# A change to a kernel

A Trainium2 kernel in raw Bass for eight cores. Each change is traced through the code before it is run; then its result is given, and at the end why.

## The inputs

From the reference program:

~~~python
D_MODEL = 1024
BATCH = 1
SEQ = 512
DEPTH = 1
MEM_LEN = 256
N_BRANCH = 3
CONV_WIDTH = D_MODEL // 2
CONV_TAPS = 3
SSM_WIDTH = D_MODEL // 2
SSM_GROUP = 16
SSM_GROUPS = SSM_WIDTH // SSM_GROUP
SSM_STATE = 64
XATTN_HEADS = 4
XATTN_HEAD_DIM = 128
XATTN_WIDTH = XATTN_HEADS * XATTN_HEAD_DIM
D_FF = 4 * D_MODEL
GATE_COLS = N_BRANCH * D_MODEL
IN_COLS = GATE_COLS + 3 * CONV_WIDTH + SSM_WIDTH + XATTN_WIDTH
ALPHA = (2.0 * DEPTH) ** 0.25
BETA = (8.0 * DEPTH) ** -0.25
LN_EPS = 1e-5
DT_MIN = 1e-3
DT_MAX = 1e-1
kernel_name = "hybrid_gated_conv_s5_xattn_deepnorm"
~~~

The reference program's inputs, by name, type and shape, before any split over the cores:

~~~text
x: float32 [1, 512, 1024]
mem: float32 [1, 256, 1024]
w_in: float32 [1, 1024, 5632]
b_gate: float32 [1, 3072]
conv_w: float32 [1, 3, 512]
w_conv_out: float32 [1, 512, 1024]
ssm_lam_re: float32 [1, 32, 64]
ssm_lam_im: float32 [1, 32, 64]
ssm_log_dt: float32 [1, 32]
ssm_b_re: float32 [1, 32, 64, 16]
ssm_b_im: float32 [1, 32, 64, 16]
ssm_c_re: float32 [1, 32, 16, 64]
ssm_c_im: float32 [1, 32, 16, 64]
ssm_d: float32 [1, 512]
w_glu: float32 [1, 512, 2048]
w_kv: float32 [1, 1024, 1024]
w_xattn_out: float32 [1, 512, 1024]
w_out: float32 [1, 1024, 1024]
ln1_g: float32 [1, 1024]
ln1_b: float32 [1, 1024]
w_up: float32 [1, 1024, 4096]
b_up: float32 [1, 4096]
w_down: float32 [1, 4096, 1024]
b_down: float32 [1, 1024]
ln2_g: float32 [1, 1024]
ln2_b: float32 [1, 1024]
~~~

## The kernel

This version passes the check below. Parts that the changes do not touch are left out, as marked.

~~~python
import math
from collections import namedtuple
from contextlib import ExitStack
import numpy as np
import concourse.bass as bass
from concourse import mybir
F32 = mybir.dt.float32
F32R = mybir.dt.float32r
I32 = mybir.dt.int32
ALU = mybir.AluOpType
ACT = mybir.ActivationFunctionType
AX = mybir.AxisListType
CORES = 8
P = 128
S, D, M = 512, 1024, 256
OWN = S // CORES
PREFIX = S - OWN
HALF = D // 2
KD = D // P
CW = D // 2
CB = CW // P
HEADS = CB
MT = M // P
GCH, NST = 16, 64
PAIRS = CW // GCH // 2
BP = PAIRS // CB
CHUNK = P
CHUNKS = S // CHUNK
LAST0 = 3 * CHUNK
OWN0 = PREFIX
D_FF = 4 * D
FP = D_FF // D
ALPHA = 2.0 ** 0.25
EPS = 1e-5
SCALE = float(P) ** -0.5
GATE_COLS = 3 * D
CONV_COL, U_COL, Q_COL = GATE_COLS, GATE_COLS + 3 * CW, GATE_COLS + 4 * CW
UNIT = 2048
SLOTS = 10
PARTS = [("x0", 1), ("u0", 1), ("x1", 1), ("u1", 1), ("ch", 4), ("g0", 4), ("g1", 4), ("bq", 4), ("mem", 1), ("kv", 4),
         ("g2", 4), ("conv", 2), ("xo", 2), ("glub", 2), ("glua", 2), ("out", 4), ("up", 4 * FP), ("down", 4 * FP)]
FIRST = {}
N_UNITS = 0
for _name, _n in PARTS:
    FIRST[_name] = N_UNITS
    N_UNITS += _n
U_ROOM, MEM_ROOM, KV_ROOM = SLOTS, SLOTS + 1, SLOTS + 3
ROOMS = {FIRST["glub"]: U_ROOM, FIRST["glua"]: MEM_ROOM, FIRST["glua"] + 1: MEM_ROOM + 1, FIRST["up"] + 4: KV_ROOM}
N_PLACES = SLOTS + len(ROOMS)
PLACE = []
# ... lines 51 to 54 left out
HALF_UNIT = UNIT // 2
UNDER_WAY = 3
FEW_UNDER_WAY = [*range(FIRST["g2"], FIRST["glub"]), *range(FIRST["up"] + 12, FIRST["down"] + 4)]
SPLIT_BUFS = 3
SPLIT_UNITS = [FIRST["u1"]] + [FIRST["ch"] + i for i in range(4)] + [FIRST["kv"] + i for i in range(4)]
N_DVE_HALVES = 2 * 5
BU_AT = 4
WARM = 3
DIRECT = [n for n in range(N_UNITS) if n not in SPLIT_UNITS + [FIRST["x0"], FIRST["x1"], FIRST["mem"]]]
def used(n):
    return DIRECT.index(n) + 1
def half_of(name, kt):
    if name == "u1":
        return kt // 2
    return 2 * SPLIT_UNITS.index(FIRST[name]) + kt
LAM_RE, LAM_IM, LOG_DT = 0, PAIRS, 2 * PAIRS
B_RE = 3 * PAIRS
B_IM = B_RE + PAIRS * GCH
D_SKIP = B_IM + PAIRS * GCH
TAPS = D_SKIP + CB
B_UP = TAPS + 3 * CB
N_PARAMS = B_UP + D_FF // P
B_DOWN, LN_ROWS = 6, 8
BIAS_GROUPS, BIAS_ROWS = 4, 8
GROUP = P // BIAS_GROUPS
PICK = 2 * 2 * OWN
UNREAD = {ACT.Exp: 41, ACT.Gelu_apprx_tanh: 42, ACT.Sigmoid: 43, ACT.Sqrt: 44}
MAGIC = 1.5 * 2.0 ** 23
LOG2E = 1.0 / math.log(2.0)
LN2_HI, LN2_LO = 0.693359375, math.log(2.0) - 0.693359375
TWO_PI_1 = 6.28125
TWO_PI_2 = round((2 * math.pi - TWO_PI_1) * 2 ** 19) / 2.0 ** 19
TWO_PI_3 = 2 * math.pi - TWO_PI_1 - TWO_PI_2
ANGLE_MAX = 1.0e5
TURN = 2 * 3.1415925
DT, MAG, ANG, TURNS, T1, T2, T3, T4, KR, KI, RDEN, A128R, A128I, A64R, A64I = range(15)
SIN, COS = range(2)
SEMAPHORES = """
    ident_ready steps_ready rates_in params_in c_in bias_in
    unit_used half_used hi_ready lo_ready kv_lo first_hi first_lo x_hi x_lo xo_ready mem_hi mem_lo
    u_out k_out k_T kT_out v_out bt_done bt_out uo_T uo_out e_done e_out m_done m_read acc_used
    c_out cz_ready cz_T conv_read z_ready bq_out bq_T bqT_out bu_done bu_read
    gates_out scores_done neg_max exps_done probs_ready probs_T pT_out o_done o_out
    states_ready y_done y_ready ys_ready gb_out merged m_T mT_out
    gain_done gain_out ln_stats ln_mixed var_ready sd_ready x1_ready x1_T x1T_out
    hpre_ready h_T relu_act h_ready result_ready
    angles sines bd_ready powers_ready mag_ready zeros_ready marks_ready pick_ready bias_hi bias_ready taps_done quarter_ready alpha_ready mixers_ready c_ready
    dve_chain pool_chain
""".split()
def build(nc, xu_in, xT_in, mem_in, units_in, halves_in, quarters_in, params_in, c_in, bias_in, out):
    with ExitStack() as stack:
        def sbuf(name, *dims, dt=F32):
            return stack.enter_context(nc.sbuf_tensor(name, [P, *dims], dt))
        def two_turns(first, then, n):
            with nc.sbuf_tensor(first, [P, n], F32R) as parts:
                pass
            return parts, sbuf(then, n)
        def part(region, at, *dims):
            n = int(np.prod(dims))
            flat = region[:, at:at + n]
            if len(dims) == 1:
                return flat
            names = "abcd"[:len(dims)]
            return flat.rearrange(f"p ({' '.join(names)}) -> p {' '.join(names)}", **dict(zip(names[1:], dims[1:])))
        KS = KD // 2
        W1 = PAIRS * (OWN + 1)
        N_DECAYS = 4 * W1
        ring = sbuf("ring", SLOTS, UNIT)
        x_parts, x_room = two_turns("x_parts", "x_room", N_DECAYS + 2 * KD * M)
        w_parts, split_room = two_turns("w_parts", "split_room", 2 * SPLIT_BUFS * HALF_UNIT)
        u_room = sbuf("u_room", CHUNKS * CW)
        x0_parts, kv_room = two_turns("x0_parts", "kv_room", 2 * MT * CW)
        mixers = sbuf("mixers", 2, P)
        powers = sbuf("powers", 2 * PAIRS * CHUNK)
# ... lines 129 to 142 left out
        small = sbuf("small", 64)
        alpha_I = sbuf("alpha_I", P)
        ps = stack.enter_context(nc.psum_tensor("ps", [P, 8, 512], F32))
        xh, xl = (part(x_parts, i * KS * S, KS, S) for i in range(2))
        x3h, x3l = (part(x_parts, 2 * KS * S + i * KS * P, KS, P) for i in range(2))
        E = [part(x_room, c * PAIRS * CHUNK, PAIRS, CHUNK) for c in range(2)]
# ... lines 149 to 154 left out
        w_hi = [part(w_parts, i * HALF_UNIT, HALF_UNIT) for i in range(SPLIT_BUFS)]
        w_lo = [part(w_parts, (SPLIT_BUFS + i) * HALF_UNIT, HALF_UNIT) for i in range(SPLIT_BUFS)]
# ... lines 157 to 164 left out
        C = part(split_room, next(late), 2, PAIRS, 2 * GCH)
# ... lines 166 to 179 left out
        angle = [part(x_room, 2 * KS * (S + P), PAIRS, CHUNK), pw[1]]
# ... lines 181 to 184 left out
        BT = part(bu_room, 0, 2, CB, P)
# ... lines 186 to 197 left out
        s = namedtuple("Semaphores", SEMAPHORES)(*[stack.enter_context(nc.semaphore(n)) for n in SEMAPHORES])
        def several(name, n):
            return [stack.enter_context(nc.semaphore(f"{name}{i}")) for i in range(n)]
        unit_in, first_in = several("unit_in", N_PLACES), several("first_in", 4)
        last_in, out_in = several("last_in", 5), several("out_in", 2)
        WARM_BANK = 7
        U_BANK, C_BANK, H_BANK, CZ_BANK, UO_BANK, BT_BANK = 0, 4, 5, 4, 0, (0, 1)
        E_BANK, M_BANK, BU_BANK, B_BANK, Q_BANK, BQT_BANK = (0, 1), (2, 4), 2, 6, 7, 0
        K_BANK, V_BANK, KT_BANK, S_BANK, PT_BANK, O_BANK = (1, 6), (7, 0), (1, 7), 0, 7, 0
        GATE_BANK, YA_BANK, Y_BANK, YC_BANK, GA_BANK, GB_BANK = (6, 5, 5), 2, 3, 4, 5, 1
        MT_BANK, OUT_BANK, GAIN_BANK, LN_BANK, X1T_BANK = 7, 6, (0, 3, 4, 0), (7, 1), 5
        UP_BANK, HT_BANK, DOWN_BANK = (0, 1, 3, 6), ((7, 5), (4, 0)), 2
        def bank(i):
            return ps[:, i, :]
        def states_of(first, n):
            return ps[:, first:first + 2, :].rearrange("p a n -> p (a n)").rearrange("p (q n) -> p q n", n=n)[:, 0:PAIRS, :]
        def bu_of(c):
            return ps[:, BU_BANK:BU_BANK + BP, c * CB * OWN:(c + 1) * CB * OWN].rearrange("p a (b t) -> p b a t", t=OWN)
        def by_pair(a):
            return a.rearrange("p (b a) t -> p b a t", a=BP)
        def raw_half(n, i):
            return places[PLACE[n]][:, i * HALF_UNIT:(i + 1) * HALF_UNIT]
        def first_x(kt):
            return raw_half(kt // 2, kt % 2)[:, 0:S]
        def first_w(kt):
            return raw_half(kt // 2, kt % 2)[:, S:S + CW]
        def first_x_cols(cols):
            return ring[:, 0:2, :].rearrange("p a (t n) -> p a t n", t=2)[:, :, :, cols]
        def by_load(a):
            return a.rearrange("p (a t) n -> p a t n", a=2)
        def raw_kts(n, cols):
            return places[PLACE[n]].rearrange("p (t n) -> p t n", n=cols)
        def landed(engine, n):
            if n in (FIRST["x0"], FIRST["u0"]):
                for kt in range(KS):
                    engine.wait_ge(first_in[kt], 16)
            else:
                engine.wait_ge(unit_in[PLACE[n]], 16 * PLACE[2:n + 1].count(PLACE[n]))
        block = stack.enter_context(nc.Block())
        @block.tensor
        def _(pe):
            def unit(n):
                landed(pe, n)
                return places[PLACE[n]]
            def transpose(dst, src):
                return pe.transpose(dst, src, ident)
            def own_x(kt):
                return xo[:, kt, :]
            def mm3(dst, lhs, rhs, start, stop):
                pe.matmul(dst, lhs[0], rhs[0], start=start, stop=False)
                pe.matmul(dst, lhs[0], rhs[1], start=False, stop=False)
                return pe.matmul(dst, lhs[1], rhs[0], start=False, stop=stop)
            def split_half(i):
                if i < N_DVE_HALVES:
                    pe.wait_ge(s.lo_ready, i + 1)
                else:
                    pe.wait_ge(s.kv_lo, i - N_DVE_HALVES + 1)
                return w_hi[i % SPLIT_BUFS], w_lo[i % SPLIT_BUFS]
            def cut(parts, at):
                return [a[:, at] for a in parts]
            def halves(b, rows, w, start, stop):
                for h in range(2):
                    last = pe.matmul(ps[h * OWN:(h + 1) * OWN, b, :], rows, w[:, h * HALF:(h + 1) * HALF], start=start, stop=stop)
                return last
            def add_rows(b, row, start, stop):
                g, q = divmod(row // 2, 2)
                rows = slice(g * GROUP, g * GROUP + BIAS_ROWS)
                pick = picks[row >= 4][rows, q * P:(q + 1) * P]
                return pe.matmul(bank(b), pick, biases[rows], start=start, stop=stop)
            def stream(name, b, rows, kts, first=0, bias=None, start=True, end=True):
                if bias is not None:
                    add_rows(b, bias, True, False)
                for kt in range(kts):
                    n = FIRST[name] + first + kt // 2
                    if n == N_UNITS - 1 and kt % 2:
                        for i in range(2):
                            pe.wait_ge(last_in[3 + i], 16)
                            cols = slice(i * HALF // 2, (i + 1) * HALF // 2)
                            w = raw_half(n, 1)[:, i * HALF:(i + 1) * HALF]
                            for h in range(2):
                                last = pe.matmul(ps[h * OWN:(h + 1) * OWN, b, cols], rows(kt), w[:, h * HALF // 2:(h + 1) * HALF // 2],
                                                 start=False, stop=i == 1)
                        last.then_inc(s.unit_used, 1)
                        return last
                    if n >= N_UNITS - 2:
                        pe.wait_ge(last_in[kt - kts + 4], 16)
                        w = raw_half(n, kt % 2)
                    else:
                        w = unit(n)[:, (kt % 2) * D:(kt % 2 + 1) * D]
                    last = halves(b, rows(kt), w, kt == 0 and start and bias is None, kt == kts - 1 and end)
                    if kt % 2:
                        last.then_inc(s.unit_used, 1)
                return last
            pe.wait_ge(s.bd_ready, 1)
            for i in range(WARM):
                pe.matmul(ps[:, WARM_BANK, 0:2 * P], bd_room[:, 0:P], bd_room[:, 0:2 * P], start=True, stop=True)
            for kt in range(KS // 2):
                pe.wait_ge(first_in[kt], 16)
                x_rows, w = first_x(kt), first_w(kt)
                for a in range(CHUNKS):
                    pe.matmul(bank(U_BANK + a), x_rows[:, a * P:(a + 1) * P], w, start=kt == 0, stop=False)
            for kt in range(KS // 2):
                pe.wait_ge(s.first_lo, 2 * kt + 2)
                for a in range(CHUNKS):
                    last = mm3(bank(U_BANK + a), (x0h[:, kt, a * P:(a + 1) * P], x0l[:, kt, a * P:(a + 1) * P]),
                               cut(u0_parts, slice(kt * CW, (kt + 1) * CW)), False, False)
            last.then_inc(s.unit_used, 1)
            for kt in range(KS):
                if kt % 2 == 0:
                    pe.wait_ge(s.x_lo, kt // 2 + 1)
                    w = split_half(half_of("u1", kt))
                for a in range(CHUNKS):
                    last = mm3(bank(U_BANK + a), (xh[:, kt, a * P:(a + 1) * P], xl[:, kt, a * P:(a + 1) * P]),
                               cut(w, slice(kt % 2 * CW, (kt % 2 + 1) * CW)), False, kt == KS - 1)
                if kt % 2:
                    last.then_inc(s.half_used, 1)
            pe.wait_ge(s.x_lo, 3)
            for kt in range(KD):
                w = split_half(half_of("ch", kt))
                rows = (x3h[:, kt, :], x3l[:, kt, :]) if kt < KS else (xh[:, kt - KS, LAST0:], xl[:, kt - KS, LAST0:])
                for i, b in enumerate((C_BANK, H_BANK)):
                    last = mm3(bank(b), rows, cut(w, slice(i * CW, (i + 1) * CW)), kt == 0, kt == KD - 1)
                last.then_inc(s.half_used, 1)
            pe.wait_ge(s.ident_ready, 2)
            pe.wait_ge(s.xo_ready, 2)
            pe.wait_ge(s.pick_ready, 1)
            pe.wait_ge(s.bias_ready, 1)
            stream("g0", GATE_BANK[0], own_x, KD, bias=0)
            pe.wait_ge(s.cz_ready, 1)
# ... lines 327 to 359 left out
            for kt in range(KD):
# ... lines 361 to 366 left out
                if kt % 2:
                    last.then_inc(s.unit_used, 1)
            pe.wait_ge(s.bq_out, 2)
            pe.wait_ge(s.bt_out, 2)
            for i in range(4):
                last = transpose(ps[:, BQT_BANK, i * P:(i + 1) * P], bq_rows[:, i * P:(i + 1) * P])
            last.then_inc(s.bq_T, 1)
            pe.wait_ge(s.mem_lo, 2)
            pe.wait_ge(s.bqT_out, 1)
            for kt in range(KD):
                w = split_half(half_of("kv", kt))
                rows = (mem_h[:, kt, :], mem_l[:, kt, :])
                for mt in range(MT):
                    for i, b in enumerate((K_BANK, V_BANK)):
                        last = mm3(bank(b[mt]), cut(rows, slice(mt * P, (mt + 1) * P)), cut(w, slice(i * CW, (i + 1) * CW)),
                                   kt == 0, kt == KD - 1)
                last.then_inc(s.half_used, 1)
                if kt == BU_AT:
                    pe.wait_ge(s.m_read, CHUNKS - 1)
# ... lines 386 to 419 left out
            def read_out(first, end):
                for q in range(first, end):
                    b, at = divmod(q, BP)
                    dst = ps[at * 2 * GCH:(at + 1) * 2 * GCH, Y_BANK, b * OWN:(b + 1) * OWN]
                    pe.matmul(dst, C[:, 0, q, :], state_r[:, q, :], start=True, stop=False)
                    last = pe.matmul(dst, C[:, 1, q, :], state_i[:, q, :], start=False, stop=True)
                return last
# ... lines 427 to 441 left out
            def gain_rows(i):
                add_rows(GAIN_BANK[i], LN_ROWS + 2 * i, True, True).then_inc(s.gain_done, 1)
# ... lines 444 to 455 left out
            def tile_of(rows, kt):
                h, nb = divmod(kt, 4)
                return rows[:, nb * P + h * OWN:nb * P + (h + 1) * OWN]
            stream("out", OUT_BANK, lambda kt: tile_of(mT, kt), KD, start=False)
            add_rows(DOWN_BANK, B_DOWN, True, False)
            def mix_stats(n):
                pe.wait_ge(s.mixers_ready, 3)
                pe.matmul(ps[:, LN_BANK[n], 0:2], avg, eps, start=True, stop=False)
                pe.wait_ge(s.ln_stats, n + 1)
                pe.matmul(ps[:, LN_BANK[n], 0:2], avg, mv, start=False, stop=True)
                pe.matmul(ps[:, LN_BANK[n], 2:3], diff, mv[:, 0:1], start=True, stop=True).then_inc(s.ln_mixed, 1)
# ... lines 467 to 476 left out
            def turn_up(p):
                pe.wait_ge(s.hpre_ready, p + 1)
                if p >= 2:
                    pe.wait_ge(s.h_ready, p - 1)
                for i in range(4):
                    last = transpose(ps[:, HT_BANK[p % 2][i // 2], (i % 2) * P:(i % 2 + 1) * P], hpre[:, p % 2, i * P:(i + 1) * P])
                last.then_inc(s.h_T, 1)
            def up(p):
                stream("up", UP_BANK[p], lambda kt: tile_of(x1T, kt), KD, first=4 * p)
            def down(p):
                pe.wait_ge(s.h_ready, p + 1)
                return stream("down", DOWN_BANK, lambda kt: tile_of(hT[:, p], kt), KD, first=4 * p, start=False, end=p == FP - 1)
            up(0)
            for p in range(1, FP):
                up(p)
                turn_up(p - 1)
            down(0)
            turn_up(FP - 1)
            for p in range(1, FP):
                down(p)
            mix_stats(1)
        @block.sync
        def _(sp):
            def freed(n):
                if n in DIRECT:
                    sp.wait_ge(s.unit_used, used(n))
                if n in SPLIT_UNITS:
                    i = 2 * (SPLIT_UNITS.index(n) + 1)
                    sp.wait_ge(s.lo_ready if i <= N_DVE_HALVES else s.kv_lo, i if i <= N_DVE_HALVES else i - N_DVE_HALVES)
                if n in (FIRST["x0"], FIRST["u0"]):
                    sp.wait_ge(s.unit_used, used(FIRST["u0"]))
                if n in (FIRST["x0"], FIRST["u0"], FIRST["x1"]):
                    sp.wait_ge(s.xo_ready, 2)
                    sp.wait_ge(s.x_lo, 3)
                if n == FIRST["mem"]:
                    sp.wait_ge(s.mem_lo, 2)
            for kt in range(KS):
                sp.dma_start(raw_half(kt // 2, kt % 2), xu_in[kt]).then_inc(first_in[kt], 16)
            sp.dma_start(params[:, :B_RE], params_in[:, :B_RE]).then_inc(s.rates_in, 16)
            streamed = 0
            for n in range(2, N_UNITS):
                before = [i for i in range(n) if PLACE[i] == PLACE[n]]
                if before:
                    freed(before[-1])
                elif PLACE[n] == U_ROOM:
                    sp.wait_ge(s.acc_used, 1)
                elif PLACE[n] in (MEM_ROOM, MEM_ROOM + 1):
                    sp.wait_ge(s.half_used, 2 * len(SPLIT_UNITS))
                elif PLACE[n] == KV_ROOM:
                    sp.wait_ge(s.o_done, 1)
                if n == FIRST["x1"]:
                    src = xT_in
# ... lines 529 to 533 left out
                if n in FEW_UNDER_WAY:
                    landed(sp, n - UNDER_WAY)
                if n >= N_UNITS - 2:
                    if n == N_UNITS - 2:
                        for i in range(2):
                            sp.dma_start(raw_half(n, i), halves_in[i]).then_inc(last_in[i], 16)
                    else:
                        sp.dma_start(raw_half(n, 0), halves_in[2]).then_inc(last_in[2], 16)
                        for i in range(2):
                            sp.dma_start(raw_half(n, 1)[:, i * HALF:(i + 1) * HALF], quarters_in[i]).then_inc(last_in[3 + i], 16)
                else:
                    sp.dma_start(places[PLACE[n]], src).then_inc(unit_in[PLACE[n]], 16)
                if n == FIRST["u1"]:
                    sp.dma_start(params[:, B_RE:], params_in[:, B_RE:]).then_inc(s.params_in, 16)
            for i in range(2):
                sp.wait_ge(s.result_ready, i + 1)
                half = slice(i * HALF // 2, (i + 1) * HALF // 2)
                sp.dma_start(out[:, half], res[:, half]).then_inc(out_in[i], 16)
            for i in range(2):
                sp.wait_ge(out_in[i], 16)
        @block.gpsimd
        def _(pool):
            links = [0]
            def link(ins):
                ins.then_inc(s.pool_chain, 1)
                links[0] += 1
                pool.wait_ge(s.pool_chain, links[0])
            pool.memset(bd_room[:], 0.0).then_inc(s.bd_ready, 1)
            pool.memset(quarter[:, SIN:SIN + 1], 0.0).then_inc(s.quarter_ready, 1)
            pool.memset(quarter[:, COS:COS + 1], TURN / 4).then_inc(s.quarter_ready, 1)
            pool.memset(raw_bias, 0.0).then_inc(s.zeros_ready, 1)
            pool.wait_ge(s.zeros_ready, 1)
# ... lines 566 to 571 left out
            landed(pool, FIRST["x0"])
            pool.tensor_copy(by_load(xo[:, 0:KS, :]), first_x_cols(slice(OWN0, S))).then_inc(s.xo_ready, 1)
            landed(pool, FIRST["x1"])
            pool.tensor_copy(xo[:, KS:KD, :], raw_kts(FIRST["x1"], S)[:, :, OWN0:]).then_inc(s.xo_ready, 1)
            pool.wait_ge(s.ident_ready, 2)
            pool.tensor_scalar(alpha_I[:], ident, ALPHA, None, ALU.mult).then_inc(s.alpha_ready, 1)
            def spread(pick):
                pool.tensor_copy(pick.rearrange("p (a t) -> p a t", t=OWN), picked.unsqueeze(2).broadcast_to([P, 4, OWN])).then_inc(s.pick_ready, 1)
# ... lines 580 to 585 left out
            pool.memset(mags[:, :, 0:1], 0.0).then_inc(s.mag_ready, 1)
            pool.wait_ge(s.half_used, 2 * len(SPLIT_UNITS))
            link(pool.memset(C, 0.0))
            pool.wait_ge(s.c_in, 16)
            for c in range(2):
                for g in range(2):
                    h = slice(g * NST, (g + 1) * NST)
                    pool.tensor_copy(C[h, c, :, g * GCH:(g + 1) * GCH], c_in_rows[h, c]).then_inc(s.c_ready, 1)
            pool.wait_ge(s.c_ready, 4)
            for h in range(2):
                link(pool.tensor_tensor(avg[:, h * OWN:(h + 1) * OWN], ident[:, 0:OWN], ident[:, OWN:P], ALU.add))
            link(pool.tensor_scalar(avg, avg, 0.5, None, ALU.mult))
            pool.tensor_tensor(diff, ident, avg, ALU.subtract).then_inc(s.mixers_ready, 1)
            pool.memset(eps[:, 0:1], 0.0).then_inc(s.mixers_ready, 1)
            pool.memset(eps[:, 1:2], EPS).then_inc(s.mixers_ready, 1)
        @block.scalar
        def _(act):
            act.wait_ge(s.zeros_ready, 1)
            for g in range(BIAS_GROUPS):
                act.dma_start(raw_bias[g * GROUP:g * GROUP + BIAS_ROWS], bias_in[g]).then_inc(s.bias_in, 16)
            def copy(dst, src, done):
                act.activation(dst, src, ACT.Copy).then_inc(done, 1)
            def load_table(func):
                unread = UNREAD[func]
                act.activation(small[:, unread:unread + 1], ident[:, 0:1], func)
            def split_hi(first, end):
                for i in range(first, end):
                    n = SPLIT_UNITS[i // 2]
                    if i % 2 == 0:
                        landed(act, n)
                    if i >= SPLIT_BUFS:
                        act.wait_ge(s.half_used, i - SPLIT_BUFS + 1)
                    copy(w_hi[i % SPLIT_BUFS], raw_half(n, i % 2), s.hi_ready)
            for kt in range(KS // 2):
                act.wait_ge(first_in[KS // 2 + kt], 16)
                copy(x0h[:, kt, :], first_x(KS // 2 + kt), s.first_hi)
                copy(u0_parts[0][:, kt * CW:(kt + 1) * CW], first_w(KS // 2 + kt), s.first_hi)
            landed(act, FIRST["x1"])
            for i in range(2):
                copy(xh[:, 2 * i:2 * i + 2, :], raw_kts(FIRST["x1"], S)[:, 2 * i:2 * i + 2, :], s.x_hi)
                if i == 0:
                    split_hi(0, 1)
            split_hi(1, 2)
            copy(by_load(x3h), first_x_cols(slice(LAST0, S)), s.x_hi)
            act.wait_ge(s.unit_used, used(FIRST["u0"]))
            split_hi(2, N_DVE_HALVES)
            act.wait_ge(s.bias_in, 16 * BIAS_GROUPS)
            act.activation(biases[:], raw_bias, ACT.Copy, scale=-1.0).then_inc(s.bias_hi, 1)
            act.wait_ge(s.half_used, half_of("u1", KS - 1) + 1)
            act.wait_ge(s.bd_ready, 2)
            for a in range(CHUNKS - 1):
                copy(u[:, a, :], bank(U_BANK + a), s.u_out)
            copy(u[0:OWN, CHUNKS - 1, :], ps[0:OWN, U_BANK + CHUNKS - 1, :], s.u_out)
            copy(uOwn[OWN:P, :], ps[OWN:P, U_BANK + CHUNKS - 1, :], s.u_out)
            act.wait_ge(s.half_used, half_of("ch", KD - 1) + 1)
            copy(c_rows, bank(C_BANK), s.c_out)
            act.wait_ge(s.quarter_ready, 2)
            for i, (c, turns) in enumerate(((SIN, TURN), (COS, -TURN))):
                act.wait_ge(s.angles, i + 1)
                act.activation(phases[:, c], angle[c][:, :, 0:OWN + 1], ACT.Sin, bias=quarter[:, c:c + 1], scale=turns).then_inc(s.sines, 1)
                act.activation(late_phases[c], angle[c][:, :, OWN + 1:], ACT.Sin, bias=quarter[:, c:c + 1], scale=turns).then_inc(s.sines, 1)
            def gate(g):
                act.wait_ge(s.unit_used, used(FIRST[f"g{g}"] + 3))
                act.activation(sg[g], bank(GATE_BANK[g]), ACT.Sigmoid).then_inc(s.gates_out, 1)
            gate(0)
            gate(1)
            for e in range(2 * CB):
                c, b = divmod(e, CB)
                act.wait_ge(s.e_done, e + 1)
                copy(E[c][:, b * BP:(b + 1) * BP, :].rearrange("p q n -> p (q n)"), bank(E_BANK[e % 2]), s.e_out)
            for c in range(2):
                act.wait_ge(s.bt_done, c + 1)
                copy(BT[:, c].rearrange("p b n -> p (b n)"), bank(BT_BANK[c]), s.bt_out)
            act.wait_ge(s.unit_used, used(FIRST["bq"] + 3))
            copy(bq_rows[:, 0:CW // 2], ps[:, B_BANK, 0:CW // 2], s.bq_out)
            copy(bq_rows[:, CW // 2:CW], ps[:, Q_BANK, 0:CW // 2], s.bq_out)
            split_hi(N_DVE_HALVES, N_DVE_HALVES + 1)
            act.wait_ge(s.bq_T, 1)
            copy(bqT, bank(BQT_BANK), s.bqT_out)
            split_hi(N_DVE_HALVES + 1, N_DVE_HALVES + SPLIT_BUFS)
            split_hi(N_DVE_HALVES + SPLIT_BUFS, 2 * len(SPLIT_UNITS))
            act.wait_ge(s.half_used, 2 * len(SPLIT_UNITS))
            act.dma_start(c_in_rows, c_in).then_inc(s.c_in, 16)
            for mt in range(MT):
                copy(k_rows[:, mt, :], bank(K_BANK[mt]), s.k_out)
            for mt in range(MT):
                copy(v[:, mt, :], bank(V_BANK[mt]), s.v_out)
            act.wait_ge(s.k_T, 1)
            for i in range(2):
                copy(kT[:, 2 * i:2 * i + 2, :].rearrange("p h m -> p (h m)"), bank(KT_BANK[i]), s.kT_out)
            act.wait_ge(s.ident_ready, 2)
            load_table(ACT.Exp)
# ... lines 678 to 689 left out
            load_table(ACT.Sigmoid)
            act.wait_ge(s.unit_used, used(FIRST["glub"] + 1))
            act.activation(sg[3], bank(GB_BANK), ACT.Sigmoid).then_inc(s.gb_out, 1)
            def gain_copy(i):
                act.wait_ge(s.gain_done, i + 1)
                scale = 1.0 if i % 2 else -0.5
                act.activation(gains[:, i, :], bank(GAIN_BANK[i]), ACT.Copy, scale=scale).then_inc(s.gain_out, 1)
            gain_copy(0)
            gain_copy(1)
# ... lines 699 to 702 left out
            def sqrt_var(n):
                act.wait_ge(s.var_ready, n + 1)
                act.activation(sd, ve, ACT.Sqrt).then_inc(s.sd_ready, 1)
# ... lines 706 to 709 left out
            def copy_up(p):
                act.wait_ge(s.unit_used, used(FIRST["up"] + 4 * p + 3))
                if p >= 2:
                    act.wait_ge(s.h_T, p - 1)
                copy(hpre[:, p % 2, :], bank(UP_BANK[p]), s.hpre_ready)
            def relu_up(p):
                act.wait_ge(s.h_T, p + 1)
                if p:
                    act.wait_ge(s.h_ready, p)
                for nb in range(2):
                    for h in range(2):
                        at = nb * P + h * OWN
                        c = B_UP + p * KD + 4 * h + nb
                        act.activation(relu[:, at:at + OWN], ps[:, HT_BANK[p % 2][0], at:at + OWN], ACT.Relu,
                                       bias=params[:, c:c + 1]).then_inc(s.relu_act, 1)
# ... lines 725 to 731 left out
        def _(dve):
            links = [0]
            def link(ins):
                ins.then_inc(s.dve_chain, 1)
                links[0] += 1
                dve.wait_ge(s.dve_chain, links[0])
            def tt(dst, a, b, op):
                link(dve.tensor_tensor(dst, a, b, op))
            def sv(i):
                return sm[:, i, :]
            def vexp(dst, src):
                c, n, r, bits = sv(T1), sv(T2), sv(T3), smi[:]
                link(dve.tensor_scalar(c, src, -104.0, 89.0, ALU.max, ALU.min))
                link(dve.tensor_scalar(n, c, LOG2E, MAGIC, ALU.mult, ALU.add))
                link(dve.tensor_scalar(n, n, MAGIC, None, ALU.subtract))
                link(dve.scalar_tensor_tensor(r, n, -LN2_HI, c, ALU.mult, ALU.add))
                link(dve.scalar_tensor_tensor(r, n, -LN2_LO, r, ALU.mult, ALU.add))
                link(dve.tensor_scalar(n, n, -127.0, 128.0, ALU.max, ALU.min))
                link(dve.tensor_scalar(bits, n, 127.0, None, ALU.add))
                link(dve.tensor_scalar(bits, bits, 23, None, ALU.logical_shift_left))
                link(dve.tensor_scalar(c, r, 1.0 / math.factorial(7), None, ALU.mult))
                for k in (6, 5, 4, 3, 2, 1):
                    link(dve.scalar_tensor_tensor(c, c, 1.0 / math.factorial(k), r, ALU.add, ALU.mult))
                link(dve.scalar_tensor_tensor(dst, c, 1.0, bits.bitcast(F32), ALU.add, ALU.mult))
            lr, li, ld = (params[:, c:c + PAIRS] for c in (LAM_RE, LAM_IM, LOG_DT))
            for kt in range(KS // 2):
                dve.wait_ge(s.first_hi, 2 * kt + 1)
                dve.tensor_tensor(x0l[:, kt, :], first_x(KS // 2 + kt), x0h[:, kt, :].bitcast(F32), ALU.subtract).then_inc(s.first_lo, 1)
                dve.wait_ge(s.first_hi, 2 * kt + 2)
                cols = slice(kt * CW, (kt + 1) * CW)
                dve.tensor_tensor(u0_parts[1][:, cols], first_w(KS // 2 + kt), u0_parts[0][:, cols].bitcast(F32),
                                  ALU.subtract).then_inc(s.first_lo, 1)
            dve.wait_ge(s.rates_in, 16)
            vexp(sv(DT), ld)
            tt(sv(ANG), li, sv(DT), ALU.mult)
            link(dve.tensor_scalar(sv(ANG), sv(ANG), -ANGLE_MAX, ANGLE_MAX, ALU.max, ALU.min))
            link(dve.tensor_scalar(sv(T1), sv(ANG), 1.0 / (2 * math.pi), MAGIC, ALU.mult, ALU.add))
            link(dve.tensor_scalar(sv(T1), sv(T1), MAGIC, None, ALU.subtract))
            for piece in (TWO_PI_1, TWO_PI_2, TWO_PI_3):
                link(dve.scalar_tensor_tensor(sv(ANG), sv(T1), -piece, sv(ANG), ALU.mult, ALU.add))
            link(dve.tensor_scalar(sv(TURNS), sv(ANG), 1.0 / (2 * math.pi), None, ALU.mult))
            def split_lo(first, end, done=s.lo_ready):
                for i in range(first, end):
                    dve.wait_ge(s.hi_ready, i + 1)
                    dve.tensor_tensor(w_lo[i % SPLIT_BUFS], raw_half(SPLIT_UNITS[i // 2], i % 2), w_hi[i % SPLIT_BUFS].bitcast(F32),
                                      ALU.subtract).then_inc(done, 1)
            def split_kv(first, end):
                split_lo(N_DVE_HALVES + first, N_DVE_HALVES + end, s.kv_lo)
            for i in range(2):
                dve.wait_ge(s.x_hi, i + 1)
                dve.tensor_tensor(xl[:, 2 * i:2 * i + 2, :], raw_kts(FIRST["x1"], S)[:, 2 * i:2 * i + 2, :],
                                  xh[:, 2 * i:2 * i + 2, :].bitcast(F32), ALU.subtract).then_inc(s.x_lo, 1)
                split_lo(i, i + 1)
            dve.wait_ge(s.x_hi, 3)
            dve.tensor_tensor(by_load(x3l), first_x_cols(slice(LAST0, S)), by_load(x3h.bitcast(F32)), ALU.subtract).then_inc(s.x_lo, 1)
            dve.wait_ge(s.params_in, 16)
            dve.wait_ge(s.ident_ready, 2)
            dve.wait_ge(s.steps_ready, 1)
            table = [P, PAIRS, CHUNK]
            each_step = steps.unsqueeze(1).broadcast_to(table)
            tt(angle[SIN], each_step, sv(TURNS).unsqueeze(2).broadcast_to(table), ALU.mult)
            link(dve.tensor_scalar(angle[COS], angle[SIN], MAGIC, MAGIC, ALU.add, ALU.subtract))
            split_lo(2, 3)
            dve.tensor_tensor(angle[SIN], angle[SIN], angle[COS], ALU.subtract).then_inc(s.angles, 1)
            dve.wait_ge(s.angles, 1)
            dve.scalar_tensor_tensor(angle[COS], angle[SIN], -1.0, angle[SIN], ALU.mult, ALU.max).then_inc(s.angles, 1)
            split_lo(3, N_DVE_HALVES)
            marks = ident.rearrange("p (g j) -> p g j", g=BIAS_GROUPS)[:, :, 0:BIAS_ROWS]
            by_place = small[:, 48:48 + BIAS_ROWS]
            link(dve.tensor_reduce(by_place, marks.rearrange("p g j -> p j g"), axis=AX.X, op=ALU.add))
            by_part = by_place.rearrange("p (q t h) -> p q t h", q=2, t=2)
            for q in range(2):
                dve.tensor_tensor(picked[:, 2 * q:2 * q + 2], by_part[:, q, 0], by_part[:, q, 1], ALU.add).then_inc(s.marks_ready, 1)
            link(dve.tensor_reduce(is_lo, by_part[:, :, 1], axis=AX.XY, op=ALU.add))
            dve.wait_ge(s.bias_hi, 1)
            dve.scalar_tensor_tensor(biases[:], biases[:].bitcast(F32), is_lo, raw_bias, ALU.mult, ALU.add).then_inc(s.bias_ready, 1)
            dve.wait_ge(s.c_out, 1)
            dve.tensor_tensor(cz_rows, c_rows, bank(H_BANK), ALU.mult).then_inc(s.cz_ready, 1)
            tt(sv(T4), lr, sv(DT), ALU.mult)
            vexp(sv(MAG), sv(T4))
            link(dve.memset(pw[0][:, :, 0:1], 1.0))
            link(dve.tensor_copy(pw[0][:, :, 1], sv(MAG)))
            m = 1
            while m < CHUNK - 1:
                n = min(m, CHUNK - 1 - m)
                tt(pw[0][:, :, m + 1:m + n + 1], pw[0][:, :, 1:n + 1], pw[0][:, :, m:m + 1].broadcast_to([P, PAIRS, n]), ALU.mult)
                m += n
            dve.wait_ge(s.sines, 4)
            for c, out_c in ((SIN, 1), (COS, 0)):
                link(dve.tensor_tensor(pw[out_c][:, :, 0:OWN + 1], pw[0][:, :, 0:OWN + 1], phases[:, c], ALU.mult))
                link(dve.tensor_tensor(pw[out_c][:, :, OWN + 1:], pw[0][:, :, OWN + 1:], late_phases[c], ALU.mult))
            dve.memset(small[:, 40:41], 0.0).then_inc(s.powers_ready, 1)
            dve.wait_ge(s.cz_T, 1)
            czT = bank(CZ_BANK).rearrange("p (b t) -> p b t", t=P)
# ... lines 826 to 829 left out
            dve.tensor_copy(uT[:].rearrange("p b t -> p (b t)"), ps[:, UO_BANK, 0:CB * OWN]).then_inc(s.uo_out, 1)
            tt(sv(T1), lr, lr, ALU.mult)
            tt(sv(T2), li, li, ALU.mult)
            tt(sv(T1), sv(T1), sv(T2), ALU.add)
            link(dve.reciprocal(sv(RDEN), sv(T1)))
            ar, ai = (pw[c][:, :, 1] for c in range(2))
            link(dve.tensor_scalar(sv(T1), ar, -1.0, None, ALU.add))
            tt(sv(KR), sv(T1), lr, ALU.mult)
            tt(sv(T2), ai, li, ALU.mult)
# ... lines 839 to 869 left out
            for k in (1, 2):
                tt(cy[:, 1], cz[:, :, k:OWN + k], tap[k], ALU.mult)
                tt(cy[:, 0], cy[:, 0], cy[:, 1], ALU.add)
            dve.memset(small[:, 46:47], 0.0).then_inc(s.taps_done, 1)
            def split_mem():
                landed(dve, FIRST["mem"])
                dve.wait_ge(s.half_used, half_of("ch", KD - 1) + 1)
                for i in range(2):
                    at = slice(i * KS, (i + 1) * KS)
                    dve.tensor_copy(mem_h[:, at, :], raw_kts(FIRST["mem"], M)[:, at, :]).then_inc(s.mem_hi, 1)
                for i in range(2):
                    dve.wait_ge(s.mem_hi, i + 1)
                    at = slice(i * KS, (i + 1) * KS)
                    dve.tensor_tensor(mem_l[:, at, :], raw_kts(FIRST["mem"], M)[:, at, :], mem_h[:, at, :].bitcast(F32),
                                      ALU.subtract).then_inc(s.mem_lo, 1)
            dve.wait_ge(s.m_done, 1)
            mr, mi = (states_of(M_BANK[c], CHUNKS * GCH).rearrange("p q (a c) -> p q a c", c=GCH) for c in range(2))
# ... lines 887 to 928 left out
            def flat(a):
                return a.rearrange("p q t -> p (q t)")
# ... lines 931 to 938 left out
            dve.tensor_tensor(state_r, state_r, tmp64, ALU.subtract)
            dve.scalar_tensor_tensor(state_i, ti, -1.0, tr, ALU.mult, ALU.subtract).then_inc(s.states_ready, 1)
            dve.wait_ge(s.scores_done, 1)
            link(dve.tensor_reduce(rmax, bank(S_BANK).rearrange("p (a m) -> p a m", m=M), axis=AX.X, op=ALU.max))
            dve.tensor_scalar(nmax, rmax, -SCALE, None, ALU.mult).then_inc(s.neg_max, 1)
            dve.wait_ge(s.exps_done, 2)
            link(dve.reciprocal(rinv, rsum))
            link(dve.tensor_scalar(probs[:, 0, :], probs[:, 0, :], rinv[:, 0:1], None, ALU.mult))
            dve.tensor_scalar(probs[:, 1, :], probs[:, 1, :], rinv[:, 1:2], None, ALU.mult).then_inc(s.probs_ready, 1)
            dve.wait_ge(s.y_done, 1)
            for b in range(CB):
                dve.scalar_tensor_tensor(cy[:, 0, b, :], uT[:, b, :], params[:, D_SKIP + b:D_SKIP + b + 1],
                                         ps[:, Y_BANK, b * OWN:(b + 1) * OWN], ALU.mult, ALU.add).then_inc(s.y_ready, 1)
            m0, m1, m2 = (mm[:, i, :] for i in range(3))
            dve.wait_ge(s.unit_used, used(FIRST["conv"] + 1))
            dve.wait_ge(s.gates_out, 3)
            dve.wait_ge(s.y_done, 1)
            tt(m0, bank(YA_BANK), sg[0], ALU.mult)
            dve.wait_ge(s.unit_used, used(FIRST["xo"] + 1))
            tt(m1, bank(YC_BANK), sg[2], ALU.mult)
            tt(m0, m0, m1, ALU.add)
            dve.wait_ge(s.gb_out, 1)
            tt(m1, sg[1], sg[3], ALU.mult)
            dve.wait_ge(s.unit_used, used(FIRST["glua"] + 1))
            tt(m2, bank(GA_BANK), m1, ALU.mult)
            dve.tensor_tensor(m0, m0, m2, ALU.add).then_inc(s.merged, 1)
            def norm(n, row, gain, dst, done, pieces):
# ... lines 966 to 976 left out
                for i in range(pieces):
                    at = slice(i * HALF // pieces, (i + 1) * HALF // pieces)
                    dve.scalar_tensor_tensor(dst[:, at], dst[:, at], ry, gains[:, gain + 1, at], ALU.mult, ALU.add).then_inc(done, 1)
            dve.wait_ge(s.unit_used, used(FIRST["out"] + 3))
            dve.wait_ge(s.gain_out, 2)
            norm(0, bank(OUT_BANK), 0, x1, s.x1_ready, 2)
            for p in range(FP):
# ... lines 984 to 993 left out
                dve.tensor_tensor(hT[:, p, :], relu, relu, ALU.mult).then_inc(s.h_ready, 1)
            dve.wait_ge(s.unit_used, used(N_UNITS - 1))
            norm(1, bank(DOWN_BANK), 2, res, s.result_ready, 2)
def layout(x, mem, w_in, b_gate, conv_w, w_conv_out, ssm_lam_re, ssm_lam_im, ssm_log_dt, ssm_b_re, ssm_b_im, ssm_c_re,
           ssm_c_im, ssm_d, w_glu, w_kv, w_xattn_out, w_out, ln1_g, ln1_b, w_up, b_up, w_down, b_down, ln2_g, ln2_b):
    def k_units(w, per, cols):
        return w.reshape(-1, per, P, cols).transpose(0, 2, 1, 3).reshape(-1, P, UNIT)
    win = w_in[0]
# ... lines 1002 to 1009 left out
    def states(a):
        return a.reshape(PAIRS, 2, NST, -1).transpose(1, 2, 0, 3).reshape(P, -1)
# ... lines 1012 to 1031 left out
def program(nc, shapes):
    aps = {f"{name}_in": nc.dram_tensor(f"in_{name}", list(shape), F32, kind="ExternalInput").ap() for name, shape in shapes.items()}
    out = nc.dram_tensor("out", [P, HALF], F32, kind="ExternalOutput").ap()
    build(nc, **aps, out=out)
# ... lines 1036 to 1050 left out
~~~

## The check

Each version is built for the chip and then run in the instruction-level simulator with its race detector on. The run must end, and the outputs must be finite and agree with the reference within bounds. A version can fail by a data race, a semaphore race, a deadlock, NaN or inf, wrong values, a read of memory that it has not written, or a refusal by the build. The simulator fills memory that was never written with NaN and refuses most reads of bytes that still belong to an earlier tile.

## Change 1, to the kernel above

~~~diff
--- before.py
+++ after.py
@@ -91,7 +91,7 @@
 SIN, COS = range(2)
 SEMAPHORES = """
     ident_ready steps_ready rates_in params_in c_in bias_in
-    unit_used half_used hi_ready lo_ready kv_lo first_hi first_lo x_hi x_lo xo_ready mem_hi mem_lo
+    unit_used half_used hi_ready lo_ready kv_lo first_hi first_lo u1_hi u1_lo x_hi x_lo xo_ready mem_hi mem_lo
     u_out k_out k_T kT_out v_out bt_done bt_out uo_T uo_out e_done e_out m_done m_read acc_used
     c_out cz_ready cz_T conv_read z_ready bq_out bq_T bqT_out bu_done bu_read
     gates_out scores_done neg_max exps_done probs_ready probs_T pT_out o_done o_out
@@ -249,7 +249,7 @@
                 return pe.matmul(dst, lhs[1], rhs[0], start=False, stop=stop)
             def split_half(i):
                 if i < N_DVE_HALVES:
-                    pe.wait_ge(s.lo_ready, i + 1)
+                    pe.wait_ge(s.lo_ready, i)
                 else:
                     pe.wait_ge(s.kv_lo, i - N_DVE_HALVES + 1)
                 return w_hi[i % SPLIT_BUFS], w_lo[i % SPLIT_BUFS]
@@ -305,7 +305,13 @@
             for kt in range(KS):
                 if kt % 2 == 0:
                     pe.wait_ge(s.x_lo, kt // 2 + 1)
-                    w = split_half(half_of("u1", kt))
+                    if kt == 0:
+                        pe.wait_ge(s.u1_lo, 1)
+                        w = w_hi[0], w_lo[0]
+                    else:
+                        w = split_half(half_of("u1", kt))
+                if kt == 1:
+                    pe.wait_ge(s.u1_lo, 2)
                 for a in range(CHUNKS):
                     last = mm3(bank(U_BANK + a), (xh[:, kt, a * P:(a + 1) * P], xl[:, kt, a * P:(a + 1) * P]),
                                cut(w, slice(kt % 2 * CW, (kt % 2 + 1) * CW)), False, kt == KS - 1)
@@ -502,7 +508,9 @@
                     sp.wait_ge(s.unit_used, used(n))
                 if n in SPLIT_UNITS:
                     i = 2 * (SPLIT_UNITS.index(n) + 1)
-                    sp.wait_ge(s.lo_ready if i <= N_DVE_HALVES else s.kv_lo, i if i <= N_DVE_HALVES else i - N_DVE_HALVES)
+                    sp.wait_ge(s.lo_ready if i <= N_DVE_HALVES else s.kv_lo, i - 1 if i <= N_DVE_HALVES else i - N_DVE_HALVES)
+                if n == FIRST["u1"]:
+                    sp.wait_ge(s.u1_lo, 2)
                 if n in (FIRST["x0"], FIRST["u0"]):
                     sp.wait_ge(s.unit_used, used(FIRST["u0"]))
                 if n in (FIRST["x0"], FIRST["u0"], FIRST["x1"]):
@@ -623,8 +631,10 @@
             landed(act, FIRST["x1"])
             for i in range(2):
                 copy(xh[:, 2 * i:2 * i + 2, :], raw_kts(FIRST["x1"], S)[:, 2 * i:2 * i + 2, :], s.x_hi)
-                if i == 0:
-                    split_hi(0, 1)
+            landed(act, FIRST["u1"])
+            for i in range(2):
+                cols = slice(i * CW, (i + 1) * CW)
+                copy(w_hi[0][:, cols], raw_half(FIRST["u1"], 0)[:, cols], s.u1_hi)
             split_hi(1, 2)
             copy(by_load(x3h), first_x_cols(slice(LAST0, S)), s.x_hi)
             act.wait_ge(s.unit_used, used(FIRST["u0"]))
@@ -642,6 +652,8 @@
             act.wait_ge(s.quarter_ready, 2)
             for i, (c, turns) in enumerate(((SIN, TURN), (COS, -TURN))):
                 act.wait_ge(s.angles, i + 1)
+                if i == 0:
+                    act.activation(angle[COS], angle[SIN], ACT.Abs).then_inc(s.angles, 1)
                 act.activation(phases[:, c], angle[c][:, :, 0:OWN + 1], ACT.Sin, bias=quarter[:, c:c + 1], scale=turns).then_inc(s.sines, 1)
                 act.activation(late_phases[c], angle[c][:, :, OWN + 1:], ACT.Sin, bias=quarter[:, c:c + 1], scale=turns).then_inc(s.sines, 1)
             def gate(g):
@@ -763,16 +775,9 @@
                                   ALU.subtract).then_inc(s.first_lo, 1)
             dve.wait_ge(s.rates_in, 16)
             vexp(sv(DT), ld)
-            tt(sv(ANG), li, sv(DT), ALU.mult)
-            link(dve.tensor_scalar(sv(ANG), sv(ANG), -ANGLE_MAX, ANGLE_MAX, ALU.max, ALU.min))
-            link(dve.tensor_scalar(sv(T1), sv(ANG), 1.0 / (2 * math.pi), MAGIC, ALU.mult, ALU.add))
-            link(dve.tensor_scalar(sv(T1), sv(T1), MAGIC, None, ALU.subtract))
-            for piece in (TWO_PI_1, TWO_PI_2, TWO_PI_3):
-                link(dve.scalar_tensor_tensor(sv(ANG), sv(T1), -piece, sv(ANG), ALU.mult, ALU.add))
-            link(dve.tensor_scalar(sv(TURNS), sv(ANG), 1.0 / (2 * math.pi), None, ALU.mult))
             def split_lo(first, end, done=s.lo_ready):
                 for i in range(first, end):
-                    dve.wait_ge(s.hi_ready, i + 1)
+                    dve.wait_ge(s.hi_ready, i)
                     dve.tensor_tensor(w_lo[i % SPLIT_BUFS], raw_half(SPLIT_UNITS[i // 2], i % 2), w_hi[i % SPLIT_BUFS].bitcast(F32),
                                       ALU.subtract).then_inc(done, 1)
             def split_kv(first, end):
@@ -781,21 +786,33 @@
                 dve.wait_ge(s.x_hi, i + 1)
                 dve.tensor_tensor(xl[:, 2 * i:2 * i + 2, :], raw_kts(FIRST["x1"], S)[:, 2 * i:2 * i + 2, :],
                                   xh[:, 2 * i:2 * i + 2, :].bitcast(F32), ALU.subtract).then_inc(s.x_lo, 1)
-                split_lo(i, i + 1)
+                if i == 0:
+                    for j in range(2):
+                        dve.wait_ge(s.u1_hi, j + 1)
+                        cols = slice(j * CW, (j + 1) * CW)
+                        dve.tensor_tensor(w_lo[0][:, cols], raw_half(FIRST["u1"], 0)[:, cols], w_hi[0][:, cols].bitcast(F32),
+                                          ALU.subtract).then_inc(s.u1_lo, 1)
+                else:
+                    split_lo(1, 2)
             dve.wait_ge(s.x_hi, 3)
             dve.tensor_tensor(by_load(x3l), first_x_cols(slice(LAST0, S)), by_load(x3h.bitcast(F32)), ALU.subtract).then_inc(s.x_lo, 1)
             dve.wait_ge(s.params_in, 16)
             dve.wait_ge(s.ident_ready, 2)
             dve.wait_ge(s.steps_ready, 1)
+            tt(sv(ANG), li, sv(DT), ALU.mult)
+            link(dve.tensor_scalar(sv(ANG), sv(ANG), -ANGLE_MAX, ANGLE_MAX, ALU.max, ALU.min))
+            link(dve.tensor_scalar(sv(T1), sv(ANG), 1.0 / (2 * math.pi), MAGIC, ALU.mult, ALU.add))
+            link(dve.tensor_scalar(sv(T1), sv(T1), MAGIC, None, ALU.subtract))
+            for piece in (TWO_PI_1, TWO_PI_2, TWO_PI_3):
+                link(dve.scalar_tensor_tensor(sv(ANG), sv(T1), -piece, sv(ANG), ALU.mult, ALU.add))
+            link(dve.tensor_scalar(sv(TURNS), sv(ANG), 1.0 / (2 * math.pi), None, ALU.mult))
             table = [P, PAIRS, CHUNK]
             each_step = steps.unsqueeze(1).broadcast_to(table)
             tt(angle[SIN], each_step, sv(TURNS).unsqueeze(2).broadcast_to(table), ALU.mult)
+            split_lo(2, 4)
             link(dve.tensor_scalar(angle[COS], angle[SIN], MAGIC, MAGIC, ALU.add, ALU.subtract))
-            split_lo(2, 3)
+            split_lo(4, N_DVE_HALVES)
             dve.tensor_tensor(angle[SIN], angle[SIN], angle[COS], ALU.subtract).then_inc(s.angles, 1)
-            dve.wait_ge(s.angles, 1)
-            dve.scalar_tensor_tensor(angle[COS], angle[SIN], -1.0, angle[SIN], ALU.mult, ALU.max).then_inc(s.angles, 1)
-            split_lo(3, N_DVE_HALVES)
             marks = ident.rearrange("p (g j) -> p g j", g=BIAS_GROUPS)[:, :, 0:BIAS_ROWS]
             by_place = small[:, 48:48 + BIAS_ROWS]
             link(dve.tensor_reduce(by_place, marks.rearrange("p g j -> p j g"), axis=AX.X, op=ALU.add))
~~~

### Trace

1. Diff in order.
   - SEMAPHORES: adds `u1_hi`, `u1_lo`.
   - `split_half`: `lo_ready` threshold `i+1` becomes `i`.
   - PE u1 loop: kt 0 waits `u1_lo` 1 and takes `w_hi[0], w_lo[0]`; kt 1 waits `u1_lo` 2.
   - `freed`: `lo_ready` threshold `i-1`, plus `u1_lo` 2 for u1.
   - ACT: both `x_hi` copies come first, then half 0 is copied as two 512-column pieces on `u1_hi`.
   - ACT: an `Abs` from angle[SIN] to angle[COS] increments `angles`.
   - DVE: the ANG/TURNS block moves below the x splits; `hi_ready` threshold becomes `i`.
   - DVE: half 0's low part goes in two pieces on `u1_lo`; remaining splits regroup to (2,4) and (4,10); the old absolute value and its `angles` wait go.

2. Counts of `hi_ready`. Half 0 no longer increments it. ACT calls `split_hi(1,2)`, `(2,10)`, then 10, 11 to 12, and 13 to 17. After half i the value is i: half 1 gives 1, half 9 gives 9, half 10 gives 10, half 17 gives 17. `dve.wait_ge(s.hi_ready, i)` matches each, the kv halves included, since `split_kv` passes through the same function. There is no off-by-one.

3. Counts of `lo_ready`. DVE increments at halves 1, 2 to 3 and 4 to 9, so 9 in all, with value i after half i. PE at u1 kt 2 has `half_of` = 1 and waits 1; ch kt 0 is half 2 and waits 2; ch kt 7 is half 9 and waits 9. `kv_lo` starts with half 10: PE waits 1 there, untouched. Each PE wait can be met only with its own half done.

4. Slot release in `freed`. For u1, i = 2, so `lo_ready` 1 covers half 1 and `u1_lo` 2 covers both pieces of half 0. For ch+0, i = 4, wait 3 is half 3. For ch+3, i = 10, wait 9 is half 9. For kv+0, i = 12, `kv_lo` 2 is half 11. ACT's reads of the raw unit are covered too, because DVE's subtraction waited on ACT's copy first. SP cannot overwrite a unit still being read.

5. Does kt 0 read bytes still being written? HALF_UNIT is 1024 and CW 512. ACT writes `w_hi[0][:, 0:512]` and increments `u1_hi` to 1; DVE waits for 1, writes `w_lo[0][:, 0:512]`, and `u1_lo` becomes 1. PE kt 0 cuts `slice(0, 512)`. The concurrent second piece covers 512 to 1023, disjoint. At kt 1, PE keeps `w` and waits `u1_lo` 2, then cuts 512 to 1023. High pieces are ordered through DVE's wait.

6. Landing of u1. `split_hi(1,2)` has i = 1 and does not call `landed`, since that happens only for even i. The new code calls `landed(act, FIRST["u1"])` before the copies, and half 1 follows on the same engine. DVE raw reads follow `u1_hi` or `hi_ready`. The missing call in `split_hi(1,2)` is covered.

7. Buffer reuse, SPLIT_BUFS = 3. Half 3 writes `w_hi[0]` after `half_used` ≥ 1; PE makes that increment at the end of u1 kt 1, after both pieces were read. DVE's half 3 waits `hi_ready` 3, which comes after ACT's wait, so `w_lo[0]` is also free. Half 4 waits `half_used` 2, PE's kt 3. Half 9 waits 7, PE's ch kt 4 (half 6).

8. `x_hi` and `x_lo`. ACT gives `x_hi` 1, 2, then 3 after x3h. DVE waits 1, writes xl 0:2, does both u1 pieces, waits 2, writes xl 2:4, then half 1, then waits 3. PE wants `x_lo` 1, `u1_lo` 1 and 2, `x_lo` 2, `lo_ready` 1, `x_lo` 3. DVE produces exactly that sequence, and ACT waits on nothing of DVE's up to there.

9. Could the regrouping of the splits close a cycle? DVE after x3l waits `params_in`, `ident_ready`, `steps_ready`; these already stood before half 2. SP issues `params_in` straight after u1, with no new wait. DVE then does halves 2, 3, the rounding, 4 to 9, and only then `angles` 1. ACT does halves 2 to 9 before its first `angles` wait. For half 3 ACT needs `half_used` 1, for half 9 it needs 7; PE reaches 7 with `lo_ready` up to 6, and DVE gives 6 from ACT's 6. ACT's copy of u before the `angles` wait needs `half_used` 2, and `c_out` needs 10; PE reaches 10 with `lo_ready` 9. DVE's splits never wait for `angles`. No cycle appears.

10. The moved ANG block. It reads `li`, covered by `rates_in`, and `sv(DT)`, written by the linked last operation of `vexp`. Each step is linked. No printed line between the old and new place reads ANG or TURNS; the first reader is the table multiply, immediately after. The definition of `sm` is left out, so its bytes cannot be traced, but only split operations now stand between.

11. The rounding chain. angle[SIN] is written through `tt`, linked; angle[COS] is written linked after halves 2 and 3, which write only w buffers. The subtraction then reads both and increments `angles` to 1. Both inputs are complete through `dve_chain`.

12. The new Abs. ACT waits `angles` 1; that increment fires on completion of the subtraction, so angle[SIN] is final and DVE's read of angle[COS] is over. `Abs` writes angle[COS], which is `pw[1]`, and increments to 2. Can the wait for 1 be met by ACT's own increment? No, it is issued behind that wait. At i = 1 ACT waits 2 before `Sin` reads angle[COS], so the same-engine dependency has a completion wait. max(-x, x) equals |x|, so values agree. The operands are fp32 SBUF tiles, legal for ScalarE, and the Trainium skill's "ScalarE: Activation LUTs" places abs as filler in every table set.

13. Does DVE touch `pw[1]` or angle[SIN] too early now that its own wait is gone? Until `dve.wait_ge(s.sines, 4)` it writes only `pw[0]`, `sm`, marks, biases and cz_rows. The write of `pw[1]` comes after `sines` 4. The fourth increment follows ACT's wait for `angles` 2, so Abs is complete as well. angle[SIN] lies at x_room 5120 to 7167, past the 5120 columns of the x parts; `split_mem` and the E copies come behind later waits.

14. Semaphore total: about 93 named plus 26 in groups, below the 256 on the core, of which some are reserved. The named tuple builds names and handles from one list.

15. Weighing. All renumbered waits agree with their increments at first, middle and last halves. The riskiest new access is ACT's write of angle[COS] in place of DVE's, and it is closed by `act.wait_ge(s.angles, i + 1)` before and after, with `dve.wait_ge(s.sines, 4)` guarding the overwrite. What remains is a hidden line that counts on `lo_ready`, `hi_ready` or `angles`. The forecast is a pass.

Verdict before the run: it passes the check (chance of passing: 91 in 100).

### Result

The version passed the check. It also gave the right result on a Trainium2 chip.

## Why change 1 passed

A near version read memory that it had not written, or went out of bounds:

~~~text
RuntimeError: Attempt to read data for sbuf tensor small (id: 32) accessed memory that's uninitialized
~~~

From that version to this one:

~~~diff
--- before.py
+++ after.py
@@ -250,5 +250,5 @@
             def split_half(i):
                 if i < N_DVE_HALVES:
-                    pe.wait_ge(s.lo_ready, i + 1)
+                    pe.wait_ge(s.lo_ready, i)
                 else:
                     pe.wait_ge(s.kv_lo, i - N_DVE_HALVES + 1)
@@ -509,5 +509,7 @@
                 if n in SPLIT_UNITS:
                     i = 2 * (SPLIT_UNITS.index(n) + 1)
-                    sp.wait_ge(s.lo_ready if i <= N_DVE_HALVES else s.kv_lo, i if i <= N_DVE_HALVES else i - N_DVE_HALVES)
+                    sp.wait_ge(s.lo_ready if i <= N_DVE_HALVES else s.kv_lo, i - 1 if i <= N_DVE_HALVES else i - N_DVE_HALVES)
+                if n == FIRST["u1"]:
+                    sp.wait_ge(s.u1_lo, 2)
                 if n in (FIRST["x0"], FIRST["u0"]):
                     sp.wait_ge(s.unit_used, used(FIRST["u0"]))
@@ -634,5 +636,4 @@
                 cols = slice(i * CW, (i + 1) * CW)
                 copy(w_hi[0][:, cols], raw_half(FIRST["u1"], 0)[:, cols], s.u1_hi)
-            act.activation(small[:, 47:48], small[:, 47:48], ACT.Copy).then_inc(s.hi_ready, 1)
             split_hi(1, 2)
             copy(by_load(x3h), first_x_cols(slice(LAST0, S)), s.x_hi)
@@ -777,5 +778,5 @@
             def split_lo(first, end, done=s.lo_ready):
                 for i in range(first, end):
-                    dve.wait_ge(s.hi_ready, i + 1)
+                    dve.wait_ge(s.hi_ready, i)
                     dve.tensor_tensor(w_lo[i % SPLIT_BUFS], raw_half(SPLIT_UNITS[i // 2], i % 2), w_hi[i % SPLIT_BUFS].bitcast(F32),
                                       ALU.subtract).then_inc(done, 1)
~~~

The likeliest break was the renumbering. Half 0 left `hi_ready` and `lo_ready` for `u1_hi` and `u1_lo`, so after half i both counters stand at i (`kv_lo` takes over at half 10). `dve.wait_ge(s.hi_ready, i)` and `pe.wait_ge(s.lo_ready, i)` ask for that number: 1 at half 1 and 9 at half 9. `i - 1` in `freed` asks for 3 and 9 at the first and last `ch` units, and `u1_lo` 2 covers half 0. This comes from the code.

The near version kept `hi_ready` at `i + 1` by a filler, `act.activation(small[:, 47:48], small[:, 47:48], ACT.Copy).then_inc(s.hi_ready, 1)`. It reads a column of `small` that no printed line writes. The message names `small` as uninitialized, and the checker fills unwritten memory with NaN. Removing the filler and lowering the wait to `i` removes the read while the count still fits.

Its other waits would likely have hung (not run): nine printed `lo_ready` increments cannot meet the `i + 1` = 10 of half 9.

The new `Abs` is held between `angles` 1 and `angles` 2, and `dve.wait_ge(s.sines, 4)` keeps `pw[1]` from being overwritten early.

The trace in hindsight. Steps 2 to 4 decided it; their counts recompute correctly. Step 14 is false: "about 93 named plus 26 in groups"; the list holds 92 names and the groups 14 + 4 + 5 + 2 = 25, so 117, still below the 256 on the core, of which some are reserved. Step 13 is false in "it writes only `pw[0]`, `sm`, marks, biases and cz_rows": `marks` is a read view of `ident`, while `by_place`, `picked`, `is_lo` and the bits of `smi` are written. Its placement of `split_mem` rested on left-out calls, and step 10 on the unseen definition of `sm`. The pass, in the simulator and on the chip, settles step 15's doubt about a hidden line counting on `lo_ready`, `hi_ready` or `angles`.

To carry over. When one item moves off a shared counter onto its own semaphore, recount every wait on that counter, buffer release included; if a filler instruction keeps the old count instead, check that its operand was written.
